# A change to a kernel

A Trainium2 kernel in raw Bass. Each change is traced through the code before it is run; then its result is given, and at the end why.

## The inputs

From the reference program:

~~~python
D_MODEL = 1024
BATCH = 1
SEQ = 256
DEPTH = 1
GRID_W = 64
CTX_LEN = 256
N_HEADS = 4
D_KEY = D_MODEL // 2
D_VAL = D_MODEL
HEAD_K = D_KEY // N_HEADS
HEAD_V = D_VAL // N_HEADS
DECAY_RANK = 16
DECAY_TAU = 16.0
CHUNK = 64
D_CONV = D_MODEL
CONV_W = 3
D_FF = ((-(-8 * D_MODEL // 3)) + 255) // 256 * 256
EPS = 1e-6
IN_SPLITS = (D_KEY, D_KEY, D_VAL, D_VAL, 2 * DECAY_RANK, D_CONV, D_CONV, D_CONV, D_MODEL, D_MODEL)
N_IN = sum(IN_SPLITS)
Q_BLOCK = 128
D_FF_2 = 2816
FFN_RES_WEIGHT = 0.5
ADA_SUBLAYERS = 3
ADA_WIDTH = ADA_SUBLAYERS * 3 * D_MODEL
MLA_HEADS = 8
MLA_Q_RANK = 256
MLA_KV_RANK = 128
MLA_NOPE = 64
MLA_ROPE = 32
MLA_V = 64
ROPE_THETA = 10000.0
CA_HEADS = 8
CA_HEAD_DIM = 64
CA_LEFT_CHUNKS = 8
CA_BAND = CA_LEFT_CHUNKS + 1
MAX_REL_DIST = 256
CA_WIDTH = CA_HEADS * CA_HEAD_DIM
MLA_OUT_WIDTH = MLA_HEADS * MLA_V
W_IN_COLS = MLA_Q_RANK + MLA_KV_RANK + MLA_ROPE + 3 * CA_WIDTH + 2 * D_MODEL
NEG_INF = -1e30
_drawn_inputs = setup_inputs
def setup_inputs(seed=0):
    out = dict(first_inputs(seed))
    for name, value in second_inputs(seed + 1).items():
        if name != "x":
            out[name + "_2"] = value
    return out
def setup_inputs(seed=0):
    import zlib
    import numpy as np
    out = dict(_drawn_inputs(seed))
    spreads = {}
    factors = {'ctx': 2.909,
     'c_ctx': 4.092,
     'b_ada': 4.261,
     'g_mix': 6.292,
     'w_dec_up': 3.168,
     'b_dec': 38.377,
     'g_head': 64.0,
     'g_ffn': 29.118,
     'g_final': 2.794,
     'mla_q_norm_2': 8.0,
     'mla_kv_norm_2': 3.252,
     'rel_bias_2': 4.617,
     'ffn2_norm_2': 3.999}
    for name, (base, spread) in spreads.items():
        noise = np.random.default_rng([zlib.crc32(name.encode()), seed]).standard_normal(out[name].shape)
        drawn = base * np.exp(spread * noise) if base else spread * noise
        out[name] = __import__('jax').numpy.asarray(drawn.astype(out[name].dtype))
    for name, factor in factors.items():
        out[name] = (out[name] * factor).astype(out[name].dtype)
    return out
~~~

## The kernel

This version passes the check below. Parts that the changes do not touch are left out, as marked.

~~~python
import math
from contextlib import ExitStack
import concourse.bass as bass
from concourse import mybir
F32 = mybir.dt.float32
F32R = mybir.dt.float32r
U32 = mybir.dt.uint32
I32 = mybir.dt.int32
ALU = mybir.AluOpType
ACT = mybir.ActivationFunctionType
AX = mybir.AxisListType
P = 128
D = 1024
T = 256
TT = T // P
# ... lines 16 to 18 left out
RANK = 16
# ... lines 20 to 24 left out
NOPE, ROPE, VD = 64, 32, 64
HR = ROPE // 2
QH = NOPE + ROPE
NEG = -1e30
QR, KVR = 256, 128
UC = 256
RING = 3
# ... lines 32 to 49 left out
    banks, held, before = [], {}, []
# ... lines 51 to 103 left out
VEC = {"g_mix": 0, "g_ffn": 8, "ffn1_norm_2": 16, "mix_norm_2": 24, "ffn2_norm_2": 32,
# ... lines 105 to 109 left out
def build(nc, a, out):
    with ExitStack() as ctx:
        def sb(name, shape, dt=F32):
            return ctx.enter_context(nc.sbuf_tensor(name, shape, dt))
        def sem(name):
            return ctx.enter_context(nc.semaphore(name))
        X = sb("X", [P, TT, D])
        raw = [sb(f"raw{i}", [P, KD * UC]) for i in range(RING)]
        whi = [sb(f"whi{i}", [P, KD * UC], F32R) for i in range(RING)]
        wlo = [sb(f"wlo{i}", [P, KD * UC], F32R) for i in range(RING)]
        ada_raw = sb("ada_raw", [P, KD, UC])
# ... lines 121 to 127 left out
        twin = [ctx.enter_context(nc.psum_tensor(f"twin{i}", [P, 2, 512], F32)) for i in range(4)]
# ... lines 129 to 131 left out
        def at3(kb, *shape):
            n = math.prod(shape)
            v = at(kb, n)
            if len(shape) == 2:
                return v.rearrange("p (a b) -> p a b", a=shape[0])
            if len(shape) == 3:
                return v.rearrange("p (a b c) -> p a b c", a=shape[0], b=shape[1])
# ... lines 139 to 142 left out
        def cols(*shape):
            n = math.prod(shape)
# ... lines 145 to 147 left out
            return v if len(shape) == 1 else v.rearrange("p (a b) -> p a b", a=shape[0])
# ... lines 149 to 164 left out
        acc = at(0, 20 * UC)
        GR = at(20, D)
        ada0 = [at3(8 * j, KD, UC) for j in range(8)]
        ctxX = at3(64, TT, D)
        craw = at3(81, 3, KD)
        vrows = at(82, P)
        brows = at(82.5, P)
# ... lines 172 to 178 left out
        on = v_l
# ... lines 180 to 200 left out
        yT = X[:, :, :].rearrange("p t d -> p (t d)").rearrange("p (k t) -> p k t", k=KD)
        Xf = X[:, :, :].rearrange("p t d -> p (t d)")
# ... lines 203 to 222 left out
        kT2 = at3(52, H2, T)
        caq = at3(60, 4, T)
        cak = at3(64, 4, T)
        cav = at3(68, TT, 512)
        Ur = at(64, 2048)
        U = at3(72, H2, T)
        st2 = int(80 * KB)
        mx = arena[:, st2:st2 + 8].rearrange("p (a b) -> p a b", a=2)
        sm = arena[:, st2 + 8:st2 + 40].rearrange("p (a b) -> p a b", a=4)
        rin = arena[:, st2 + 40:st2 + 72].rearrange("p (a b) -> p a b", a=4)
        ss2 = arena[:, st2 + 72:st2 + 76]
        rs2 = arena[:, st2 + 76:st2 + 80]
        inv = arena[:, st2 + 80:st2 + 96]
        ang = arena[:, st2 + 96:st2 + 128]
        nrd = arena[:, st2 + 128:st2 + 160]
        posi = arena[:, st2 + 160:st2 + 162]
        posf = arena[:, st2 + 162:st2 + 164]
        siga2 = at3(24, KD, T)
        sigb2 = at3(44, KD, T)
        osb = at3(32, TT, 512)
        osb2 = at3(40, TT, 512)
        pT = [T0, T1]
        rot = [arena[:, (81 * KB) + 256 * n:(81 * KB) + 256 * n + 256].rearrange("p (t h r) -> p t h r", t=TT, h=H2)
# ... lines 246 to 251 stand in the diff
        dve_evac = sem("dve_evac")
        act_chain = sem("act_chain")
        dve_chain = sem("dve_chain")
        pool_chain = sem("pool_chain")
        ada_landed = sem("ada_landed")
        ada_landed_p = sem("ada_landed_p")
        ada_mac = sem("ada_mac")
        start_ada = [sem(f"start_ada{j}") for j in range(8)]
# ... lines 260 to 266 stand in the diff
        u_turned = sem("u_turned")
        pos_in = sem("pos_in")
        gr_in = sem("gr_in")
        ident_done = sem("ident_done")
        start_mm = sem("start_mm")
        start_row = sem("start_row")
        start_cols = sem("start_cols")
        c_zero = sem("c_zero")
        start_mod = sem("start_mod")
        consts = sem("consts")
        vec_tr = sem("vec_tr")
        vec_done = sem("vec_done")
        as_mm = sem("as_mm")
        as_done = sem("as_done")
        gr_mm = sem("gr_mm")
        gr_done = sem("gr_done")
        x_ready = sem("x_ready")
        sq_done = sem("sq_done")
        rstd_done = sem("rstd_done")
        xn_done = sem("xn_done")
        tr_done = sem("tr_done")
        h_done = sem("h_done")
        h_dve = sem("h_dve")
# ... lines 290 to 377 left out
        def ring(u):
            return u % RING
# ... lines 380 to 400 left out
        def cview(w, c0, n=UC):
            return w.rearrange("(k p) n -> p k n", p=P)[:, :, c0:c0 + n]
        def unit_source(kind, n):
# ... lines 404 to 410 left out
            if kind in first:
                w, c0 = first[kind]
                width = P if kind == "dd" else UC
                return cview(w, c0 + UC * n, width), KD, width
# ... lines 415 to 422 left out
        def ada_source(n):
            if ADA_P2 <= n < ADA_LAST:
                blk, c0 = ADA[n - n % 2]
                k = 4 * (n % 2)
                return a["w_ada_2"][0].rearrange("(p k) n -> p k n", k=KD)[:, k:k + 4, c0:c0 + 2 * UC]
            blk, c0 = ADA[n]
            w = a["w_ada"][0] if blk == 0 else a["w_ada_2"][0]
            return w.rearrange("(p k) n -> p k n", k=KD)[:, :, c0:c0 + UC]
        tok = "o (t p) d -> p (o t) d"
        block = ctx.enter_context(nc.Block())
        @block.sync
        def _(sp):
            def load_unit(u, kind, n):
                src, k, w = unit_source(kind, n)
                if u >= RING:
                    sp.wait_ge(lo_ready, u - RING + 1)
                dst = dd_w if kind == "dd" else raw[ring(u)][:, 0:k * w].rearrange("p (k w) -> p k w", k=k)
                sp.dma_start(dst, src).then_inc(landed[ring(u)], 16)
            def load_ada(n):
                sp.wait_ge(*ada_done(n - 1))
                sp.dma_start(ada_raw[:], ada_source(n)).then_inc(ada_landed, 16)
            def load_ffn(f):
# ... lines 445 to 448 left out
                def load(u, i, src, k):
                    sp.wait_ge(lo_ready, lin(3, i, u - RING + 1))
                    sp.dma_start(raw[ring(u)][:].rearrange("p (k w) -> p k w", k=k), src)\
                        .then_inc(landed[ring(u)], 16)
                def piece(a, i, b, n):
                    if isinstance(i, tuple):
                        return bass.ds(lin(a, i, b), n)
                    return slice(a * i + b, a * i + b + n)
                def step(i, m):
                    load(u0 + 2, i, w_in[:, :, piece(UC, i, UC, UC)], KD)
                    load(u0 + 3, i, w_in[:, :, piece(UC, i, DFF + UC, UC)], KD)
                    load(u0 + 4, i, w_out[:, piece(2, i, 0, 2), :], 2)
                    if f < 2:
                        n0 = NADA1 + NADAF * f
                        blk, c0 = ADA[n0 + m]
                        w = (a["w_ada"] if blk == 0 else a["w_ada_2"])[0].rearrange("(p k) n -> p k n", k=KD)
                        if n0 == NADA1 and m == 0:
                            sp.wait_ge(*ada_done(n0 - 1))
                        else:
                            sp.wait_ge(ada_mac, lin(KD, i, KD * ada_order(n0)))
                        sp.dma_start(ada_raw[:], w[:, :, piece(UC, i, c0 - UC * m, UC)]).then_inc(ada_landed, 16)
                    elif m in LAST_STEPS and i == m:
                        load_ada(ADA_LAST + LAST_STEPS.index(m))
                load(u0, 0, w_in[:, :, 0:UC], KD)
                load(u0 + 1, 0, w_in[:, :, DFF:DFF + UC], KD)
                step(0, 0)
                feed_forward_steps(sp, f, step)
                load(u0 + 3 * NF - 1, 0, w_out[:, 2 * (NF - 1):2 * NF, :], 2)
            for s, name in enumerate(("c", "c_ctx", "c_2")):
                src = a[name] if name == "c_ctx" else a[name].rearrange("o n -> (o n)")
                sp.dma_start(craw[:, s, :], src.rearrange("(p k) -> p k", k=KD)).then_inc(c_in, 16)
            def load_start(j):
                sp.dma_start(ada0[j], a["w_ada"][0].rearrange("(p k) n -> p k n", k=KD)[:, :, UC * j:UC * j + UC])\
# ... lines 482 to 497 stand in the diff
                load_start(j)
            for u, (kind, n) in enumerate(P1):
                if u >= 2:
                    load_unit(u, kind, n)
                if (kind, n) == ("gla_out", 0):
                    sp.wait_ge(on_done, 8)
                    sp.dma_start(Xr, a["x"].rearrange(tok, p=P)).then_inc(xr_in, 16)
            load_ffn(0)
            sp.wait_ge(x_ready, 2)
            for q, name in enumerate(("g_final", "final_norm_2")):
                if q == 0:
                    sp.dma_start(finrow[q], a[name].partition_broadcast(P)).then_inc(fin_in, 16)
            rb = a["rel_bias_2"]
            sp.dma_start(Ur, bass.AP(tensor=rb.tensor, offset=129 * H2, ap=[[H2, P], [1, T * H2]])).then_inc(u_in, 16)
            sp.dma_start(posi.bitcast(I32), a["positions_2"].rearrange("o (t p) -> p (o t)", p=P),
                         allow_slow_non_contiguous=True).then_inc(pos_in, 16)
            load_ffn(1)
            for n2, (kind, n) in enumerate(P2):
                load_unit(BASE_P2 + n2, kind, n)
            load_ffn(2)
            sp.wait_ge(x_ready, 6)
            sp.dma_start(finrow[1], a["final_norm_2"].partition_broadcast(P)).then_inc(fin_in, 16)
            yv = out.rearrange(tok, p=P)
            for t in range(TT):
                sp.wait_ge(out_done, t + 1)
                sp.dma_start(yv[:, t, 0:512], XN[:, t, 0:512]).then_inc(stored, 16)
                sp.wait_ge(out_act, t + 1)
                sp.dma_start(yv[:, t, 512:D], XN[:, t, 512:D]).then_inc(stored, 16)
            sp.wait_ge(stored, 64)
        def hidden_part(v, m):
            return v[:, 2 * (m % 3):2 * (m % 3) + 2, :].rearrange("p a b -> p (a b)")
        def norm_source(n):
            return ctxX if n == 0 else X[:] if n == 1 else XN
# ... lines 531 to 571 left out
        def _(pool):
# ... lines 573 to 577 left out
            def root(dst, src, width):
                link(nc.gpsimd.tensor_scalar(dst, src, 1.0 / width, EPS, ALU.mult, ALU.add))
                return nc.gpsimd.tensor_tensor(dst, dst, mhalf[:, 0:dst.shape[1]], ALU.pow)
            def gate_bias(r):
                blk, c0 = ADA[GATE_UNITS[r]]
                b = a["b_ada"] if blk == 0 else a["b_ada_2"]
                pool.dma_start(GR, b[0, c0:c0 + D].partition_broadcast(P)).then_inc(gr_in, 16)
            def negative_root(dst, src):
                return nc.gpsimd.tensor_tensor(dst, src, mhalf[:, 0:dst.shape[1]], ALU.pow)
# ... lines 587 to 654 left out
            for i in range(4):
                for d in range(2):
                    r0 = 2 * RANK * i + RANK * d
                    pool.dma_start(wdec[r0:r0 + RANK, d, :], a["w_dec_up"][0, d]).then_inc(dec_in, 16)
# ... lines 659 to 686 left out
            for n in range(ADA_P2, ADA_LAST):
                if n > ADA_P2:
                    load_ada(n)
            split_norm(5)
            gate_bias(4)
            piece_norm(2, 14, frs_done)
        @block.scalar
        def _(act):
            n_chain = [0]
            def link(ins):
                n_chain[0] += 1
                ins.then_inc(act_chain, 1)
                act.wait_ge(act_chain, n_chain[0])
            def run(o, i, f=ACT.Copy, **kw):
                return nc.scalar.activation(o, i, f, **kw)
            def split(u, i=0, count=1):
                if isinstance(i, int) and u + 3 * i >= UNITS:
                    return
                act.wait_ge(landed[ring(u)], landings(u, i))
                if not isinstance(i, int) or u + 3 * i >= RING:
                    act.wait_ge(unit_used, lin(3, i, u - RING + 1))
                run(whi[ring(u)][:], raw[ring(u)][:]).then_inc(hi_ready, count)
            def squares(n):
# ... lines 710 to 716 stand in the diff
                    act.wait_ge(x_ready, (0 if n == 2 else 4) + t + 1)
                    run(XN[:, t, D - UC:D], X[:, t, D - UC:D], ACT.Square, scale=float(D) ** -0.5,
                        accum_out=ss[:, c:c + 1]).then_inc(sq_done, 1)
            def partial_squares(n):
                act.wait_ge(x_part, 3 if n == 2 else 6)
                for t in range(TT):
                    ins = run(XN[:, t, 0:D - UC], X[:, t, 0:D - UC], ACT.Square, scale=float(D) ** -0.5,
                              accum_out=ss[:, PARTIAL[n] + t:PARTIAL[n] + t + 1])
                ins.then_inc(part_done, 1)
            def piece_squares(f):
                for t in range(TT):
                    for x in range(2):
                        j, cs = 2 * t + x, slice(512 * x, 512 * x + 512)
                        act.wait_ge(x_piece, 4 * f + j + 1)
                        run(XN[:, t, cs], X[:, t, cs], ACT.Square, scale=float(D) ** -0.5,
                            accum_out=part8[:, j:j + 1]).then_inc(sq_piece, 1)
                        if f == 0:
                            act.wait_ge(xg_piece, j + 1)
                            run(at(32 + 2 * j, 512), xg[:, t, cs], ACT.Square, scale=float(D) ** -0.5,
                                accum_out=part8[:, 4 + j:5 + j]).then_inc(sqg_piece, 1)
            def modulate(n):
                h, (hi, lo) = HF, norm_dest(n)
                act.wait_ge(as_done, n - 1)
# ... lines 740 to 766 left out
            def evac1(u):
                kind, n = P1[u]
                eng, count = EV1[u]
# ... lines 770 to 778 left out
                elif kind == "v":
                    run(v_l[:, :, UC * n:UC * n + UC], b3[0])
                    run(v_c[:, :, UC * n:UC * n + UC], b3[1]).then_inc(act_evac, 1)
# ... lines 782 to 802 left out
            def conv_tap(n):
                act.wait_ge(dve_evac, EV1[P1.index(("ch", n))][1])
                for m in range(2):
                    c = VEC["w_conv"] + KD + 2 * n + m
                    ins = run(yS[:, T * m:T * m + T], uS[:, T * m:T * m + T], scale=vec[:, c:c + 1])
                ins.then_inc(tap_done, 1)
            def log_decays(g0):
                act.wait_ge(zd_mm, 2 * g0 + 4)
                for s in range(2):
                    for g in (g0, g0 + 1):
                        d, p, order = gla_pass(g)
                        E = pair3(Eb[g] if s == 0 else Lb[g])
                        for h in range(2):
                            col = VEC["b_dec"] + H1 * d + 2 * p + h
# ... lines 817 to 887 left out
            def ffn(f):
# ... lines 889 to 900 left out
                def step(i, m):
                    silu(i, u0, 4) if m else silu(0, u0 + 1, 0)
                    split(u0 + 3, i)
                    high(i, m)
                    split(u0 + 4, i)
                    split(u0 + 5, i)
                split(u0 + 2)
# ... lines 908 to 910 left out
                split(u0 + 3 * NF)
                high(NF - 1, NF - 1)
                split(u0 + 3 * NF + 1)
            def second():
# ... lines 915 to 918 left out
                def evac2(n2):
# ... lines 920 to 935 left out
                    if kind == "cv":
                        run(cav[:, :, UC * n:UC * n + UC], b3).then_inc(act_evac, 1)
# ... lines 938 to 943 left out
                    if kind == "ukv":
                        for t in range(TT):
                            for x in range(2):
                                src = bank[2 * t + x][:].rearrange("p (h d) -> p h d", h=4)
                                run(kf[:, t, 4 * x:4 * x + 4, 0:NOPE], src[:, :, 0:NOPE])
                                dst = vm[:, t, 4 * x * VD:(4 * x + 4) * VD].rearrange("p (h d) -> p h d", h=4)
                                ins = run(dst, src[:, :, NOPE:NOPE + VD])
# ... lines 951 to 958 left out
                for n2 in range(N2):
                    if P2[n2 - 1] == ("brb", 0):
                        split(BASE_P2 + n2 + 2)
                    if n2:
                        evac2(n2 - 1)
                    if P2[n2 - 1] != ("brb", 0):
                        split(BASE_P2 + n2 + 2)
                    if n2 == 3:
                        act.wait_ge(lat_tr, 1)
                        for k in range(2):
                            c = VEC["mla_q_norm_2"] + k
                            run(latF[:, k, :], bank[6][:, T * k:T * k + T], scale=vec[:, c:c + 1])
                        act.wait_ge(lat_tr, 2)
                        c = VEC["mla_kv_norm_2"]
# ... lines 973 to 975 left out
                    for half in range(2):
                        g = head_group(n2, half)
                        if g is not None:
                            act.wait_ge(qk_tr, g + 1)
                            dst = (qT2 if g < 4 else kT2)[0:QH, 2 * (g % 4):2 * (g % 4) + 2, :]
                            run(dst, bank[6 + g % 2][0:QH, :].rearrange("p (h t) -> p h t", h=2)).then_inc(qk_sb, 1)
# ... lines 982 to 990 left out
                                ins = run(v, v, ACT.Exp, bias=mx[:, j % 2, x:x + 1], scale=-1.0,
                                          accum_out=sm[:, row, h:h + 1])
                            ins.then_inc(jp_done, 1)
                        if slot is not None and 2 <= slot < NJ + 2:
                            j = slot - 2
                            act.wait_ge(jt_mm, j + 1)
                            if j >= 2:
                                act.wait_ge(jo_mm, j - 1)
                            run(pT[j % 2], bank[7][:]).then_inc(jt_sb, 1)
                        if slot in (13, 14):
                            merge_high(0, slot - 13)
                    if P2[n2] in (("bra", 0), ("bra", 1)):
                        v = (siga2, sigb2)[P2[n2][1]]
                        act.wait_ge(act_evac, EV2[n2 - 1][1] if n2 == P2.index(("bra", 0)) else EV2[n2 - 2][1])
                        run(v, v, ACT.Sigmoid).then_inc(gates_done, 1)
                    if P2[n2] == ("bra", 1):
                        merge_high(1, 0)
                        merge_high(1, 1)
                partial_squares(5)
                evac2(N2 - 1)
            def merge_high(kk, m):
                g = 2 * kk + m
                act.wait_ge(ot_tr, g + 1)
# ... lines 1014 to 1019 stand in the diff
            run(c3.rearrange("p k s -> p s k"), craw, ACT.Silu).then_inc(c_silu, 1)
            act.wait_ge(vec_tr, 1)
            run(vec[:, 0:NVEC], bank[6][:, 0:NVEC])
            run(bcol, bank[6][:, P:P + BROWS]).then_inc(vec_done, 1)
# ... lines 1024 to 1030 stand in the diff
            split(2)
            for u in range(N1):
                if u and u not in (U_V, U_V + 1):
                    evac1(u - 1)
                if u:
                    split(u + 2)
                gla_front(u)
                gla_step(2 * (u - 1 - U_Q) + 1)
                if P1[u - 1][0] == "ch":
                    conv_tap(P1[u - 1][1])
                if P1[u - 2][0] == "ch":
                    conv_high(P1[u - 2][1])
                gla_step(2 * (u - U_Q))
                if u == U_CB + 7:
                    head_squares()
            partial_squares(2)
            evac1(N1 - 1)
            squares(2)
            modulate(2)
            ffn(0)
            piece_squares(0)
            modulate(3)
            ffn(1)
            piece_squares(1)
# ... lines 1055 to 1065 left out
        def _(pe):
# ... lines 1067 to 1074 left out
            def step_product(u, o, x, half, token_major, k, start, w0=None, check=True):
                s = ring(u)
                wh = whi[s][:].rearrange("p (k w) -> p k w", k=KD)
                wl = wlo[s][:].rearrange("p (k w) -> p k w", k=KD)
# ... lines 1079 to 1099 left out
            def keep_warm(b, count):
                for _ in range(count):
                    mm(bank[b][:, 0:P], ones[:], ones[:], True, True)
            def norm(n):
                src = norm_source(n)
                shift_and_scale(n, column_bank(n))
                for t in range(TT):
                    for b in range(4):
                        if b == 0:
                            pe.wait_ge(xn_done, 2 * n + t + 1)
                        for kk in range(2):
                            k = 2 * b + kk
                            c = T * kk + P * t
                            ins = nc.tensor.transpose(bank[norm_bank(n, b)][:, c:c + P], src[:, t, P * k:P * k + P],
# ... lines 1114 to 1117 left out
            def gate(r):
# ... lines 1119 to 1121 left out
                for x in range(2):
                    c = UC * ada_pos(g0) + 512 * x
                    ins = mm(bank[gate_bank(r) + x][:], ones[:], acc[:, c:c + 512], True, True)
                ins.then_inc(gr_mm, 1)
            def shift_and_scale(n, b):
                pe.wait_ge(*ada_done(NORM_UNITS[n][1] + 3))
                for x in range(2):
                    for k in range(KD):
                        c = UC * ada_pos(NORM_UNITS[n][x]) + P * k
                        ins = mm(bank[b][:, KD * x + k:KD * x + k + 1], acc[:, c:c + P], one, True, True)
                ins.then_inc(as_mm, 1)
            def wait_banks(u, before, ev):
                for v in before:
                    eng, count = ev[v]
                    pe.wait_ge(evac_sem[eng], count)
# ... lines 1137 to 1151 left out
            def turn_keys(g, src, done):
                src = pair3(src)
                for t in range(TT):
                    for h in range(2):
                        c = P * (2 * t + h)
                        ins = nc.tensor.transpose(bank[g][:, c:c + P], src[:, h, P * t:P * t + P], ident)
# ... lines 1158 to 1186 left out
            def scores(g):
# ... lines 1188 to 1191 left out
                for h in range(2):
                    for c in range(NC):
                        for x in range(2):
                            js = CH * c + CH // 2 * x
                            i0, ni = (CH * c, CH) if x == d else (js, CH // 2)
                            r0, c0 = js % P, P * (2 * (c // 2) + h) + i0 % P
                            ins = mm(bank[6 + g % 2][r0:r0 + CH // 2, c0:c0 + ni], k3[:, h, js:js + CH // 2],
# ... lines 1199 to 1261 left out
            def ffn(f):
                u0, n0 = BASE_FFN[f], NF * f
                def up_step(u, b, half, k):
                    s = ring(u)
                    ws = slice(P * half, P * half + P)
                    wh = whi[s][:].rearrange("p (k w) -> p k w", k=KD)[:, k, ws]
                    wl = wlo[s][:].rearrange("p (k w) -> p k w", k=KD)[:, k, ws]
# ... lines 1269 to 1275 left out
                def up(u, i, b):
                    pe.wait_ge(lo_ready, lin(3, i, u + 1))
# ... lines 1278 to 1287 left out
                def down(u, i, m, first, last):
                    pe.wait_ge(lo_ready, lin(3, i, u + 1))
                    pe.wait_ge(flo_done, lin(1, i, n0 + 1))
                    s = ring(u)
                    wh = whi[s][:].rearrange("p (k w) -> p k w", k=2)
                    wl = wlo[s][:].rearrange("p (k w) -> p k w", k=2)
# ... lines 1294 to 1309 left out
                pe.wait_ge(lo_ready, u0 + 1)
# ... lines 1311 to 1320 left out
            def second():
# ... lines 1322 to 1368 left out
                for n2, (kind, n) in enumerate(P2):
                    u = BASE_P2 + n2
                    b = BANKS2[n2]
                    s = ring(u)
                    if (kind, n) == ("out2", 0):
                        gate(3)
                    pe.wait_ge(lo_ready, u + 1)
                    wait_banks(n2, BEFORE2[n2][:1] if (kind, n) == ("bra", 0) else BEFORE2[n2], EV2)
                    if kind in ("uq", "ukv"):
                        k0, nk, w = (0, 2, 768) if kind == "uq" else (2, 1, 1024)
                        pe.wait_ge(lat_lo, 1)
                        wh = whi[s][:, 0:nk * w].rearrange("p (k w) -> p k w", k=nk)
                        wl = wlo[s][:, 0:nk * w].rearrange("p (k w) -> p k w", k=nk)
# ... lines 1382 to 1390 left out
                    elif kind in ("bra", "brb"):
# ... lines 1392 to 1394 left out
                        wh = whi[s][:].rearrange("p (k w) -> p k w", k=4)
                        wl = wlo[s][:].rearrange("p (k w) -> p k w", k=4)
# ... lines 1397 to 1430 left out
            def after_half(n2, half, job, out_group):
# ... lines 1432 to 1443 left out
                if g is not None:
# ... lines 1445 to 1453 left out
                    src = qf if g < 4 else kf
                    for h in range(2):
                        for t in range(TT):
                            c = P * (2 * h + t)
                            ins = nc.tensor.transpose(bank[6 + g % 2][0:QH, c:c + P], src[:, t, 2 * (g % 4) + h, :],
# ... lines 1459 to 1468 left out
            def start_modulation(q):
                if q:
                    pe.wait_ge(start_mod, q)
                pe.wait_ge(start_ada[q], 16)
                pe.wait_ge(start_ada[4 + q], 16)
                for k in range(KD):
                    for i in range(4):
                        x, m = divmod(i, 2)
                        ins = mm(bank[3][32 * i:32 * i + 32, 0:P], c_wide[:, k, :],
                                 ada0[4 * x + q][:, k, P * m:P * m + P], k == 0, k == KD - 1)
                ins.then_inc(start_mm, 1)
# ... lines 1480 to 1482 left out
            def start_turn(n, *quarters):
                src = norm_source(n)
                for t in range(TT):
                    pe.wait_ge(xn_done, 2 * n + t + 1)
                    for q in quarters:
                        if q >= 2:
                            pe.wait_ge((h_done, h_dve)[n], q - 1)
                        for m in range(2):
                            k = 2 * q + m
                            c = T * m + P * t
                            ins = nc.tensor.transpose(bank[norm_bank(n, q)][:, c:c + P], src[:, t, P * k:P * k + P],
                                                      ident)
                        if t == TT - 1:
                            ins.then_inc(tr_done, 1)
            def decay_quarter(q):
                if q == 0:
                    pe.wait_ge(landed[0], 16)
                    pe.wait_ge(vec_done, 1)
                pe.wait_ge(h_done, q + 1)
                pe.wait_ge(h_dve, q + 1)
                for m in range(2):
                    k = 2 * q + m
                    for i in range(4):
                        x, th = 1 - i // 2, i % 2
                        ins = mm(bank[0][32 * i:32 * i + 32, 0:P], dd_w[:, k, 0:2 * RANK],
                                 start_h[x][q][:, m, P * th:P * th + P], k == 0, k == KD - 1)
                if q == 3:
# ... lines 1510 to 1517 stand in the diff
                    for half in range(2):
                        for k in (2 * q, 2 * q + 1):
                            ins = step_product(1, o[:, T * half:T * half + T], x, half, False, k,
# ... lines 1521 to 1541 stand in the diff
            turn_rows(2)
            key_part(1)
            start_turn(0, 3)
            start_turn(1, 3)
            start_modulation(3)
            decay_quarter(2)
            turn_rows(3)
            key_part(2)
            decay_quarter(3)
            key_part(3)
            gla(U_K, 0)
            for u, (kind, n) in enumerate(P1):
                if u < 2:
                    continue
                b = BANKS1[u]
                if kind == "mix_out" and n == 0:
                    gate(0)
                pe.wait_ge(lo_ready, u + 1)
                wait_banks(u, BEFORE1[u], EV1)
                x = B if kind in ("conv_out", "gla_out") else A
                first = {"conv_out": (vlo_done, 0), "gla_out": (onlo_done, 0), "mix_out": (mglo_done, 0)}
                if kind in first and n == 0:
                    first_product(u, bank[b[0]], x, 2, kind in TOKEN_MAJOR, *first[kind]).then_inc(unit_used, 1)
                    continue
# ... lines 1566 to 1595 left out
        def _(dve):
# ... lines 1597 to 1609 left out
            def rest(o, x, hi):
                return tt(o, x, hi.bitcast(F32), ALU.subtract)
            def split(u, i=0, count=1):
                if isinstance(i, int) and u + 3 * i >= UNITS:
                    return
                dve.wait_ge(hi_ready, lin(3, i, u + 1))
                rest(wlo[ring(u)][:], raw[ring(u)][:], whi[ring(u)][:]).then_inc(lo_ready, count)
            def adapt(n, i, dst, blk):
                s = 0 if blk == 0 else 2
                arrived, count = ada_landing(n)
                dve.wait_ge(arrived, lin(16, i, count))
                for k in range(KD):
                    if k:
                        dve.wait_ge(ada_mac, lin(KD, i, KD * ada_order(n) + k))
                        ins = stt(dst, ada_raw[:, k, :], c3[:, k, s:s + 1], dst, ALU.mult, ALU.add)
                    else:
                        ins = ts(dst, ada_raw[:, k, :], c3[:, k, s:s + 1], None, ALU.mult)
                    ins.then_inc(ada_mac, 1)
            def adapt_half(n):
                m, h = n - n % 2, n % 2
                dst = acc[:, UC * ada_pos(m):UC * ada_pos(m) + 2 * UC]
                dve.wait_ge(*ada_landing(n))
                for k in range(4):
                    c = c3[:, 4 * h + k, 2:3]
                    if h or k:
                        dve.wait_ge(ada_mac, KD * ada_order(n) + 2 * k)
                        ins = stt(dst, ada_half[:, k, :], c, dst, ALU.mult, ALU.add)
                    else:
                        ins = ts(dst, ada_half[:, k, :], c, None, ALU.mult)
                    ins.then_inc(ada_mac, 2)
            def columns(n, b, gain, bias0, src):
                dve.wait_ge(as_mm, n - 1)
                for s in src:
# ... lines 1643 to 1653 left out
            def norm(n):
                src, dst = (ctxX if n == 0 else xg if n == 3 else X), norm_source(n)
                for t in range(TT):
                    c = 2 * n + t
                    dve.wait_ge(rstd_done, c + 1)
                    ts(dst[:, t, :], src[:, t, :], rstd[:, c:c + 1], None, ALU.mult).then_inc(xn_done, 1)
# ... lines 1660 to 1662 left out
            def start_columns(q):
# ... lines 1664 to 1669 left out
                if q == 0:
                    dve.wait_ge(vec_done, 1)
# ... lines 1672 to 1674 left out
                g = VEC["g_mix"] + 2 * q
                stt(scale[:, :, k], scale[:, :, k], 1.0, vec[:, g:g + 2].unsqueeze(1).to_broadcast(both),
                    ALU.add, ALU.mult).then_inc(start_mod, 1)
            def start_quarter(q):
# ... lines 1679 to 1687 left out
                for s, (hi, lo) in ((1, (B_hi, B_lo)), (0, (A_hi, A_lo))):
                    dve.wait_ge(hhi_done, 2 * q + (1 if s else 2))
                    rest(lo[:, ks, :], start_h[s][q], hi[:, ks, :]).then_inc(hlo_done, 2)
# ... lines 1691 to 1693 left out
            def norm_low(n):
# ... lines 1695 to 1698 left out
                def low(k):
# ... lines 1700 to 1702 left out
                    rest(lo[:, k, :], h[:, k, :], hi[:, k, :]).then_inc(hlo_done, 1)
# ... lines 1704 to 1714 left out
            def conv(n):
                def tap(j, m):
                    c = VEC["w_conv"] + KD * j + 2 * n + m
# ... lines 1718 to 1730 left out
            def conv_low(n):
                dve.wait_ge(vhi_done, n + 1)
                rest(B_lo[:, 2 * n:2 * n + 2, :], uS.rearrange("p (m t) -> p m t", m=2), B_hi[:, 2 * n:2 * n + 2, :])\
                    .then_inc(vlo_done, 1)
            def evac1(u):
# ... lines 1736 to 1755 left out
                elif kind == "ga":
                    dve.wait_ge(onhi_done, n + 1)
                    rest(B_lo[:, two, :], bank[6 + n % 2][:].rearrange("p (m t) -> p m t", m=2), B_hi[:, two, :])\
# ... lines 1759 to 1762 left out
                elif kind == "gla_out":
# ... lines 1764 to 1771 left out
                    rest(A_lo[:, two, :], T3, A_hi[:, two, :]).then_inc(mglo_done, 1)
# ... lines 1773 to 1776 left out
            def residual(u, n, b, count, old):
                T = (T0, T1)[n % 2].rearrange("p (t d) -> p t d", t=TT)
                cs = slice(UC * n, UC * n + UC)
# ... lines 1780 to 1782 left out
                g = GR[:, cs].unsqueeze(1).to_broadcast([P, TT, UC])
                tt(T, bank[b][:].rearrange("p (t d) -> p t d", t=TT), g, ALU.mult).then_inc(dve_evac, 1)
                dve.wait_ge(dve_evac, count)
                if old is Xr and n == 0:
                    dve.wait_ge(xr_in, 16)
                tt(X[:, :, cs], old[:, :, cs], T, ALU.add).then_inc(x_part, 1)
            def last_residual(u, b, old):
                n = 3
                T3 = T1.rearrange("p (t d) -> p t d", t=TT)
                cs = slice(UC * n, UC * n + UC)
                dve.wait_ge(x_part, 2 if old is Xr else 5)
                for t in range(TT):
# ... lines 1795 to 1798 left out
                    ins = tt(T3[:, t, :], bank[1 if t else b][:, 0:UC], GR[:, cs], ALU.mult)
# ... lines 1800 to 1804 left out
                    tt(X[:, t, cs], old[:, t, cs], T3[:, t, :], ALU.add).then_inc(x_ready, 1)
            def log_decays(g0):
                for s in range(2):
                    dve.wait_ge(z_abs, 2 * g0 + 2 * s + 2)
                    for g in (g0, g0 + 1):
# ... lines 1810 to 1813 left out
                        for h in range(2):
                            col = VEC["b_dec"] + H1 * d + 2 * p + h
# ... lines 1816 to 1891 left out
            def gla_front(u):
# ... lines 1893 to 1896 left out
                if u == U_K + 1:
                    log_decays(2)
                    sums(2)
                    split(U_V + 2)
# ... lines 1901 to 1927 left out
            def ffn(f):
# ... lines 1929 to 1941 left out
                def low(i, m):
                    dve.wait_ge(fhi_done, lin(1, i, n0 + 1))
                    rest(hidden_part(B_lo, m), hF, hidden_part(B_hi, m)).then_inc(flo_done, 1)
                def step(i, m):
                    product(i, 4 if m else 0)
                    split(u0 + 3, i)
                    low(i, m)
                    split(u0 + 4, i)
                    if f < 2:
                        n1 = NADA1 + NADAF * f
                        if isinstance(i, int):
                            dst = acc[:, UC * (NADAF * f + i):UC * (NADAF * f + i) + UC]
                        else:
                            dst = acc[:, bass.ds(lin(UC, i, UC * NADAF * f), UC)]
                        adapt(n1, i, dst, ADA[n1 + m][0])
                    elif m in LAST_STEPS and i == m:
                        n1 = ADA_LAST + LAST_STEPS.index(m)
                        adapt(n1, 0, acc[:, UC * ada_pos(n1):UC * ada_pos(n1) + UC], ADA[n1][0])
                    split(u0 + 5, i)
                split(u0 + 2)
# ... lines 1962 to 1964 left out
                split(u0 + 3 * NF)
# ... lines 1966 to 1969 left out
                split(u0 + 3 * NF + 1)
                if f != 1:
                    dve.wait_ge(fin_in, 16 * (f // 2 + 1))
                for t in range(TT):
                    for x in range(2):
# ... lines 1975 to 1980 left out
                        tt(X[:, t, cs], X[:, t, cs], yF[j], ALU.add).then_inc(x_piece, 1)
                        if f != 1:
                            dve.wait_ge(x_piece, 4 * f + j + 1)
                            tt(yF[j], X[:, t, cs], finrow[f // 2][:, cs], ALU.mult).then_inc(xg_piece, 1)
            def scaled_rows():
                dve.wait_ge(xg_piece, 4)
                for t in range(TT):
                    dve.wait_ge(frs_done, t + 1)
                    ts(X[:, t, :], xg[:, t, :], rstd[:, 12 + t:13 + t], None, ALU.mult).then_inc(x_ready, 1)
# ... lines 1990 to 1997 left out
            def second():
# ... lines 1999 to 2005 left out
                link(ts(nrd, ang, 1.0 / (2 * math.pi), magic, ALU.mult, ALU.add))
# ... lines 2007 to 2011 left out
                ts(nrd, nrd, -1.0, math.pi / 2, ALU.mult, ALU.add).then_inc(ang_done, 1)
                def evac2(n2):
# ... lines 2014 to 2028 left out
                    if kind == "brb":
                        def merged_low(x):
                            k = slice(4 * n + 2 * x, 4 * n + 2 * x + 2)
                            dve.wait_ge(mghi_done, 4 + 2 * n + x + 1)
                            rest(A_lo[:, k, :], siga2[:, k, :], A_hi[:, k, :]).then_inc(mglo_done, 1)
# ... lines 2034 to 2050 left out
                        if n == 0:
                            split(BASE_P2 + n2 + 3)
                            merged_low(0)
                            merged_low(1)
                    if kind == "out2" and n < 3:
                        residual(u, n, b[0], EV2[n2][1], X)
                    elif kind == "out2":
                        last_residual(u, b[0], X)
# ... lines 2059 to 2077 left out
                def job(j):
# ... lines 2079 to 2094 left out
                    nc.vector.tensor_reduce(mx[:, j % 2, 0:nh], s3, AX.X, ALU.min).then_inc(jx_done, 1)
# ... lines 2096 to 2105 left out
                def merge_low(kk, m):
# ... lines 2107 to 2109 left out
                    rest(B_lo[:, k, :], b[:].rearrange("p (m t) -> p m t", m=2), B_hi[:, k, :]).then_inc(olo_done, 1)
                for n2 in range(N2):
                    if n2:
                        evac2(n2 - 1)
                    if job_slot(n2, 0) is None and P2[n2 - 1] != ("brb", 0):
                        split(BASE_P2 + n2 + 2)
# ... lines 2116 to 2122 left out
                    if n2 == 3:
                        dve.wait_ge(lat_hi, 1)
                        rest(B_lo[:, 0:3, :], latF, B_hi[:, 0:3, :]).then_inc(lat_lo, 1)
                    for half in range(2):
                        slot = job_slot(n2, half)
                        if slot is not None and slot < NJ:
                            if slot == 6:
                                dve.wait_ge(u_turned, 1)
                            job(slot)
                        if slot is not None and half == 0:
                            split(BASE_P2 + n2 + 2)
                        if slot == 10:
                            heads_out(0, osb)
                        if slot in (13, 14):
                            merge_low(0, slot - 13)
                        if slot == 15:
                            heads_out(1, osb2)
                    if P2[n2] == ("bra", 1):
                        merge_low(1, 0)
                        merge_low(1, 1)
                    if n2 in ADA2_STEP:
                        adapt_half(ADA_P2 + ADA2_STEP.index(n2))
                    if P2[n2] == ("out2", 0):
                        gate_row(3)
                        dve.wait_ge(gr_done, 4)
                evac2(N2 - 1)
            start_copy(0)
# ... lines 2150 to 2156 stand in the diff
            split(2)
            for u in range(N1):
                if u:
                    evac1(u - 1)
                gla_step(2 * (u - 1 - U_Q) + 1)
                if u and u != U_V:
                    split(u + 2)
                gla_front(u)
                gla_step(2 * (u - U_Q))
                if u in (U_Q + 1, U_Q + 2):
                    decayed_queries(u - U_Q - 1)
                if P1[u - 1][0] == "ch":
                    conv(P1[u - 1][1])
                if P1[u - 2][0] == "ch":
                    conv_low(P1[u - 2][1])
                if u == U_CB + 8:
                    norm_heads()
                if u in MOD_STEP:
                    n = MOD_STEP[u]
                    adapt(n, 0, acc[:, UC * ada_pos(n):UC * ada_pos(n) + UC], ADA[n][0])
                if P1[u] == ("mix_out", 0):
                    gate_row(0)
                    dve.wait_ge(gr_done, 1)
            evac1(N1 - 1)
            norm(2)
            columns(2, column_bank(2), VEC["g_ffn"], bias_col(2), (0,))
# ... lines 2183 to 2185 left out
            columns(3, column_bank(3), VEC["ffn1_norm_2"], bias_col(3), (0,))
# ... lines 2187 to 2190 left out
            columns(4, column_bank(4), VEC["mix_norm_2"], bias_col(4), (0,))
# ... lines 2192 to 2194 left out
            columns(5, column_bank(5), VEC["ffn2_norm_2"], bias_col(5), (0,))
# ... lines 2196 to 2198 left out
def turn_parts():
    left, parts = 2 * math.pi, []
    for _ in range(4):
        e = math.floor(math.log2(left))
        step = 2.0 ** (e - 7)
        p = math.floor(left / step) * step
# ... lines 2205 to 2208 left out
INS = ["x", "c", "ctx", "c_ctx", "w_ada", "b_ada", "g_mix", "w_in", "w_dec_up", "b_dec", "g_head", "w_gla_out",
       "w_conv", "w_conv_out", "w_mix_out", "g_ffn", "w_ffn_in", "w_ffn_out", "g_final", "c_2", "positions_2",
       "w_ada_2", "b_ada_2", "ffn1_norm_2", "ffn1_w_in_2", "ffn1_w_out_2", "mix_norm_2", "w_in_2", "mla_q_norm_2",
       "mla_w_uq_2", "mla_kv_norm_2", "mla_w_ukv_2", "rel_bias_2", "w_branch_a_2", "w_branch_b_2", "w_out_2",
       "ffn2_norm_2", "ffn2_w_in_2", "ffn2_w_out_2", "final_norm_2"]
def kernel(**inputs):
# ... lines 2215 to 2219 left out
    for name in INS:
        v = np.ascontiguousarray(inputs[name])
        arrays[f"in_{name}"] = v
        args[name] = nc.dram_tensor(f"in_{name}", v.shape, mybir.dt.from_np(v.dtype), kind="ExternalInput").ap()
# ... lines 2224 to 2227 left out
~~~

## The check

Each version is built for the chip and then run in the instruction-level simulator with its race detector on. The run must end, and the outputs must be finite and agree with the reference within bounds. A version can fail by a data race, a semaphore race, a deadlock, NaN or inf, wrong values, a read of memory that it has not written, or a refusal by the build. The simulator fills memory that was never written with NaN and refuses most reads of bytes that still belong to an earlier tile.

## Change 1, to the kernel above

~~~diff
--- before.py
+++ after.py
@@ -246,6 +246,8 @@
                for n in range(4)]
         landed = [sem(f"landed{i}") for i in range(RING)]
         hi_ready = sem("hi_ready")
+        k0_hi = sem("k0_hi")
+        k0_lo = sem("k0_lo")
         lo_ready = sem("lo_ready")
         unit_used = sem("unit_used")
         act_evac = sem("act_evac")
@@ -260,7 +262,7 @@
         c_in = sem("c_in")
         c_silu = sem("c_silu")
         vec_in = sem("vec_in")
-        x_in = [sem("x_in0"), sem("x_in1")]
+        x_in = [sem(f"{name}_in{t}") for name in ("ctx", "x") for t in range(TT)]
         dec_in = sem("dec_in")
         xr_in = sem("xr_in")
         u_in = sem("u_in")
@@ -482,16 +484,10 @@
                     .then_inc(start_ada[j], 16)
             load_start(0)
             load_start(4)
-            sp.dma_start(ctxX, a["ctx"].rearrange(tok, p=P)).then_inc(x_in[0], 16)
-            for name, r0 in VEC.items():
-                v = a[name]
-                n = math.prod(v.shape) // P
-                src = bass.AP(tensor=v.tensor, offset=0, ap=[[P, n], [1, P]])
-                sp.dma_start(vrows[r0:r0 + n, :], src).then_inc(vec_in, 16)
-            for name, r0, n in (("b_ada", 0, 48), ("b_ada_2", 48, 72)):
-                src = bass.AP(tensor=a[name].tensor, offset=0, ap=[[P, n], [1, P]])
-                sp.dma_start(brows[r0:r0 + n, :], src).then_inc(vec_in, 16)
-            sp.dma_start(X[:], a["x"].rearrange(tok, p=P)).then_inc(x_in[1], 16)
+            for name, dst, arrived in (("ctx", ctxX, x_in[0:2]), ("x", X, x_in[2:4])):
+                src = a[name].rearrange(tok, p=P)
+                for t in range(TT):
+                    sp.dma_start(dst[:, t, :], src[:, t, :]).then_inc(arrived[t], 16)
             load_unit(0, *P1[0])
             load_unit(1, *P1[1])
             for j in (1, 5, 2, 6, 3, 7):
@@ -710,7 +706,7 @@
                 for t in range(TT):
                     c = 2 * n + t
                     if n < 2:
-                        act.wait_ge(x_in[n], 16)
+                        act.wait_ge(x_in[2 * n + t], 16)
                         run(wlo[1 + n][:, D * t:D * t + D], (ctxX if n == 0 else X)[:, t, :], ACT.Square,
                             accum_out=ss[:, c:c + 1]).then_inc(sq_done, 1)
                         continue
@@ -1014,6 +1010,14 @@
                 k = 4 * kk + 2 * m
                 b = bank[6] if kk == 0 else bank[m]
                 run(B_hi[:, k:k + 2, :], b[:].rearrange("p (m t) -> p m t", m=2)).then_inc(ohi_done, 1)
+            for name, r0 in VEC.items():
+                v = a[name]
+                n = math.prod(v.shape) // P
+                src = bass.AP(tensor=v.tensor, offset=0, ap=[[P, n], [1, P]])
+                act.dma_start(vrows[r0:r0 + n, :], src).then_inc(vec_in, 16)
+            for name, r0, n in (("b_ada", 0, 48), ("b_ada_2", 48, 72)):
+                src = bass.AP(tensor=a[name].tensor, offset=0, ap=[[P, n], [1, P]])
+                act.dma_start(brows[r0:r0 + n, :], src).then_inc(vec_in, 16)
             act.wait_ge(c_in, 48)
             act.wait_ge(c_zero, 1)
             run(c_wide[:, :, 0:2].rearrange("p k s -> p s k"), craw[:, 0:2, :], ACT.Silu)
@@ -1024,7 +1028,9 @@
             squares(0)
             squares(1)
             start_quarter(0)
-            split(1, count=2)
+            act.wait_ge(landed[ring(1)], 16)
+            run(whi[ring(1)][:, 0:2 * UC], raw[ring(1)][:, 0:2 * UC]).then_inc(k0_hi, 1)
+            run(whi[ring(1)][:, 2 * UC:], raw[ring(1)][:, 2 * UC:]).then_inc(hi_ready, 2)
             start_quarter(1)
             start_quarter(2)
             start_quarter(3)
@@ -1510,8 +1516,10 @@
                     ins.then_inc(unit_used, 1)
             def key_part(q):
                 if q == 0:
+                    pe.wait_ge(k0_lo, 1)
+                    pe.wait_ge(vec_done, 1)
+                if q == 1:
                     pe.wait_ge(lo_ready, 2)
-                    pe.wait_ge(vec_done, 1)
                 b = BANKS1[1]
                 for x, o in ((B, bank[b[1]]), (A, bank[b[0]])):
                     pe.wait_ge(hlo_done, 4 * q + (2 if x is B else 4))
@@ -1521,21 +1529,21 @@
                                                k == 0 and half == 0, None, False)
                 if q == 3:
                     ins.then_inc(unit_used, 1)
-            pe.wait_ge(c_silu, 1)
-            start_modulation(0)
             pe.wait_ge(ident_done, 1)
             pe.wait_ge(vec_in, 16 * (len(VEC) + 2))
             nc.tensor.transpose(bank[6][:, 0:NVEC], vrows[0:NVEC, :], ident[0:NVEC, 0:NVEC])
             nc.tensor.transpose(bank[6][:, P:P + BROWS], brows[0:BROWS, :], ident[0:BROWS, 0:BROWS])\
                 .then_inc(vec_tr, 1)
+            pe.wait_ge(c_silu, 1)
+            start_modulation(0)
             turn_rows(0)
             start_turn(0, 0, 1)
             start_turn(1, 0, 1)
+            decay_quarter(0)
+            key_part(0)
             start_modulation(1)
-            decay_quarter(0)
+            start_turn(0, 2)
             turn_rows(1)
-            key_part(0)
-            start_turn(0, 2)
             start_turn(1, 2)
             start_modulation(2)
             decay_quarter(1)
@@ -2150,7 +2158,10 @@
             norm(0)
             norm(1)
             start_quarter(0)
-            split(1, count=2)
+            dve.wait_ge(k0_hi, 1)
+            rest(wlo[ring(1)][:, 0:2 * UC], raw[ring(1)][:, 0:2 * UC], whi[ring(1)][:, 0:2 * UC]).then_inc(k0_lo, 1)
+            dve.wait_ge(hi_ready, 2)
+            rest(wlo[ring(1)][:, 2 * UC:], raw[ring(1)][:, 2 * UC:], whi[ring(1)][:, 2 * UC:]).then_inc(lo_ready, 2)
             start_quarter(1)
             start_quarter(2)
             start_quarter(3)
~~~

### Trace

1. Hunks in order.
 - Semaphores `k0_hi` and `k0_lo` are added.
 - `x_in` grows from 2 to 4: ctx t0, ctx t1, x t0, x t1.
 - SP loads `ctxX` and `X` one `t` at a time, and the `vrows`/`brows` loads leave its queue.
 - ACT `squares(n)` waits on `x_in[2 * n + t]`.
 - ACT issues the `vrows`/`brows` DMAs before its wait on `c_in`.
 - ACT `split(1, count=2)` becomes two `run`s over columns 0:512 and 512: of `raw[1]` and `whi[1]`.
 - PE `key_part(0)` waits on `k0_lo`; `key_part(1)` waits on `lo_ready` 2.
 - PE order: the row transposes into bank 6 precede `c_silu` and `start_modulation(0)`; `decay_quarter(0)` and `key_part(0)` precede `start_modulation(1)`; `start_turn(0, 2)` precedes `turn_rows(1)`.
 - DVE `split(1, count=2)` becomes two `rest`s.

2. Input loads. `src[:, t, :]` of `"o (t p) d -> p (o t) d"` has 128 partitions by 1024 contiguous floats; `dst[:, t, :]` has the same shape. The store `yv[:, t, 0:512]` slices the same view. Each of the four DMAs has its own semaphore, reaching 16 once. The Trainium skill (DMA page) says the full 16 means the data landed, so no shared count can mix two transfers.

3. Who reads each half first? `squares(0)`: t=0 waits on `x_in[0]`, t=1 on `x_in[1]`. `squares(1)`: t=0 on `x_in[2]`, t=1 on `x_in[3]`. Each reads only `[:, t, :]`. DVE `norm(n)` reads `src[:, t, :]` after `rstd_done` c+1, and the statistic for c comes from `sq_done` for the same t. For n=1, `norm` writes X in place; that half of X landed before its square ran. Does another reader use `x_in[0]` in the old sense? No printed line does; the omitted Pool lines cannot be inspected. The access closes on the per-t wait.

4. Vector rows. Every DMA adds 16 to `vec_in`, and PE waits for `16 * (len(VEC) + 2)`, the total of all of them. Intermediate mixing does not matter. ACT may issue DMAs by HWDGE. The destinations are at 82 and 82.5 KB, `craw` is at 81, and `ctxX` ends at 64 + 8 = 72 KB. No earlier printed writer touches `vrows` or `brows`. Any later reuse of the area is after PE's reads, which end in `vec_tr`, awaited by ACT before `vec_done`. The DMA issues stand before all ACT waits, so they depend on nothing.

5. Does the early transpose form a cycle with ACT? ACT: issue DMAs, wait `c_in` 48 and `c_zero`, Silu runs, `c_silu` 1, then wait `vec_tr` 1. PE: `ident_done`, `vec_in`, two transposes giving `vec_tr`, then `c_silu`. ACT reaches `c_silu` without PE, and PE reaches `vec_tr` without ACT computing. No cycle. Bank 6 gets the transposes and bank 3 gets `start_modulation(0)`, so the swap does not join two writers of one bank.

6. ACT split of unit 1. Width 256, KD 8: the tensor has 2048 columns. The first run covers 0:512, the second 512:2048; together all of `whi[1]`. The old helper for u=1, i=0 waited on `landed[1]` and, since 1 < RING, on no `unit_used`. `landings(1, 0)` is omitted, but unit 1 is the first load into slot 1, so 16 is its full count. `hi_ready` goes 0 to 2 on the second run, so DVE's `wait_ge(hi_ready, 2)` cannot pass on part of a unit. Unit 2 then waits for 3, as before.

7. DVE split of unit 1. The first `rest` waits on `k0_hi` and reads 0:512 of raw and whi; the second waits on `hi_ready` 2. Is `wlo[1]` still scratch of `squares(0)`? ACT's squares write `wlo[1][:, 0:2048]`. DVE has passed `rstd_done` 2 in `norm(0)`, which rests on `sq_done`, so those writes are complete. `squares(1)` uses `wlo[2]`. `lo_ready` becomes 2 only on the second `rest`; PE waited on `k0_lo` already in `key_part(0)`. No gap.

8. Does `key_part(0)` read past column 512? Its k values are 0 and 1. With `"p (k w) -> p k w", k=KD`, w=256, these are columns 0:256 and 256:512. Both lie in the finished part. `key_part(1)` reads k=2,3 (columns 512:1024) after `lo_ready` 2. Later parts follow on the same queue; q=3 covers k=6,7 and ends at 2048. DVE's second `rest` writes columns 512 onward while PE reads 0:512 of `wlo[1]`, disjoint bytes. `vec_done` is kept in q=0.

9. Transposes `start_turn(0, 2)` and `start_turn(1, 2)`. `tr_done` increments: 2 for (0;0,1), 2 for (1;0,1), then 5 and 6. The relative order of these calls is the same before and after, so counting waits see the same events. q=2 waits `h_done` 1 or `h_dve` 1, which frees the bank from quarter 0. Those come from `start_quarter(0)`, which `decay_quarter(0)` already needs.

10. Bank 3 reuse. `start_modulation(1)` waits on `start_mod` 1, from DVE `start_columns(0)`. Issuing it later only adds time after that reader. `turn_rows(1)` still follows `start_modulation(1)`. Its target bank is unprinted; only `start_turn(0, 2)` crossed it, while `turn_rows(1)` also moved after `key_part(0)`. `key_part(0)` previously ran between `turn_rows(1)` and the later column read, so its banks already had to be apart from the turned rows.

11. The dangerous order: PE now needs `hlo_done` 4 and `k0_lo` before it issues `start_modulation(1)`. Could DVE need that modulation's `start_mm` 2 before giving them? DVE runs `start_copy(0)`, `norm(0)`, `norm(1)`, `start_quarter(0)`, then the first `rest`. The call that performs the copy for quarter 1 is unprinted. If it stands at the head of `start_quarter(1)`, DVE reaches `k0_lo` freely. If `start_quarter(0)` contained a prefetch of quarter 1, DVE would wait for `start_mm` 2 while PE waited for `k0_lo`: a deadlock on every schedule. The deciding lines (the body of `start_quarter` around its `hhi_done` loop) are left out. The printed lines of that function use only quarter q (`hhi_done` 2q+1 or 2q+2, `start_h[s][q]`), and show no wait on the next one.

12. ACT side of the same question: ACT supplies `k0_hi` after `start_quarter(0)`. The hidden body again is unprinted. `h_done` 1 and `hhi_done` come from work that PE has already fed through `turn_rows(0)` and the two `start_turn` calls. `decay_quarter(0)` needs `landed[0]`, `vec_done` and quarter 0's h, all before `start_modulation(1)`.

13. `start_quarter(1)` onward. PE issues `start_modulation(1)`, then `start_turn(0, 2)` needing `h_done` 1, already satisfied, then `turn_rows(1)`. DVE's copy for quarter 1 needs only `start_modulation(1)`. `key_part(1)` needs `lo_ready` 2, given before DVE's `start_quarter(1)`. No printed wait points backward.

14. Weighing. Slices, counts and semaphore totals close. The riskiest new access is `key_part(0)` reading a quarter of `wlo[1]`, closed by `pe.wait_ge(k0_lo, 1)` together with k limited to 0 and 1. The remaining risk is a hidden next-quarter copy inside `start_quarter(0)`, which would hang. The printed lines give no such wait, so the forecast is a pass with that reservation.

Verdict before the run: it passes the check (chance of passing: 70 in 100).

### Result

The version passed the check. It also gave the right result on a Trainium2 chip.

## Why change 1 passed

A near version failed with a semaphore race:

~~~text
SemaphoreRace: Activation (I-855) waits for semaphore $127 x_in0 >= 16, which can be met by SP (I-57) (incremented it to 16) and also by SP (I-58) (incremented it to 32): on hardware the wait may pass after either.
~~~

From that version to this one:

~~~diff
--- before.py
+++ after.py
@@ -263,5 +263,5 @@
         c_silu = sem("c_silu")
         vec_in = sem("vec_in")
-        x_in = [sem("x_in0"), sem("x_in1")]
+        x_in = [sem(f"{name}_in{t}") for name in ("ctx", "x") for t in range(TT)]
         dec_in = sem("dec_in")
         xr_in = sem("xr_in")
@@ -485,8 +485,8 @@
             load_start(0)
             load_start(4)
-            for name, dst, arrived in (("ctx", ctxX, x_in[0]), ("x", X, x_in[1])):
+            for name, dst, arrived in (("ctx", ctxX, x_in[0:2]), ("x", X, x_in[2:4])):
                 src = a[name].rearrange(tok, p=P)
                 for t in range(TT):
-                    sp.dma_start(dst[:, t, :], src[:, t, :]).then_inc(arrived, 16)
+                    sp.dma_start(dst[:, t, :], src[:, t, :]).then_inc(arrived[t], 16)
             load_unit(0, *P1[0])
             load_unit(1, *P1[1])
@@ -707,5 +707,5 @@
                     c = 2 * n + t
                     if n < 2:
-                        act.wait_ge(x_in[n], 16 * (t + 1))
+                        act.wait_ge(x_in[2 * n + t], 16)
                         run(wlo[1 + n][:, D * t:D * t + D], (ctxX if n == 0 else X)[:, t, :], ACT.Square,
                             accum_out=ss[:, c:c + 1]).then_inc(sq_done, 1)
~~~

The place that could most easily have broken is the split load of `ctxX` and `X`. ACT now starts the square of each `t` as soon as that half has arrived.

The passing code gives each transfer its own counter. It has four semaphores, `.then_inc(arrived[t], 16)` on each DMA, and `act.wait_ge(x_in[2 * n + t], 16)` before each square. Only one DMA can meet each wait.

The near version kept two semaphores. Both context DMAs added 16 to `x_in[0]`, and ACT waited for `16 * (t + 1)`. The message names `x_in0 >= 16` and two SP increments, I-57 and I-58, so the waiting ACT instruction is likely the square of context `t` = 0. That wait could be met with the second transfer's increments.

The deciding rule is in the message, and the Trainium skill (DMA page) states the same for hardware. The SDMA engines finish independently, so two DMAs in flight on one semaphore can reach 16 together before the first has landed. Issue order on SP does not prevent this.

The other new early read, `key_part(0)`, is held by `pe.wait_ge(k0_lo, 1)`. It touches only k = 0 and 1, columns 0:512. `key_part(1)` waits for `lo_ready` 2.

The trace in hindsight. The forecast was right. Steps 2 and 3 decided it: one semaphore per transfer and a matching per-`t` wait, which is what the near version lacked. Steps 6 to 8 closed the split of unit 1, and their counts recompute.

Step 9's claim that `h_done` 1 "frees the bank from quarter 0", steps 11 to 13 on the modulation copy for quarter 1, and step 10 on the target bank of `turn_rows(1)` rested on left-out lines. The pass settles step 11's doubt about a deadlock on every schedule: there is none.

To carry over. When one DMA load is cut into pieces that are consumed separately, check that each piece in flight has its own semaphore. While the pieces are in flight together, a threshold below their total on a shared one does not show which piece landed.
